# A change to a kernel

A Trainium2 kernel in Tile. Each change is traced through the code before it is run; then its result is given, and at the end why.

## The inputs

From the reference program:

~~~python
D_MODEL = 2048
BATCH = 1
SEQ = 256
DEPTH = 1
N_MIXERS = 2
N_HEADS = 16
HEAD_DIM = D_MODEL // N_HEADS
MOBA_BLOCK = 256
MOBA_TOPK = 3
Q_CHUNK = 64
CONV_WIDTH = 31
N_GROUPS = 4
EXPERTS_PER_GROUP = 8
TOP_K_EXPERTS = 2
D_EXPERT = D_MODEL // 4
LN_EPS = 1e-5
NEG_INF = -1e30
DEEPNORM_ALPHA = (2.0 * DEPTH) ** 0.25
DEEPNORM_BETA = (8.0 * DEPTH) ** -0.25
N_ATTN_LAYERS = (DEPTH + N_MIXERS - 1) // N_MIXERS
N_CONV_LAYERS = DEPTH // N_MIXERS
kernel_name = "hybrid_moba_conformer_hmoe_deepnorm"
_drawn_inputs = setup_inputs
def setup_inputs(seed: int = 0) -> dict:
    key = jax.random.key(seed)
    ks = jax.random.split(key, 24)
    D, F, G, E = D_MODEL, D_EXPERT, N_GROUPS, EXPERTS_PER_GROUP
    f32 = jnp.float32
    nrm = lambda k, shape, s: jax.random.normal(k, shape, f32) * s
    ones_n = lambda k, shape: 1.0 + 0.02 * jax.random.normal(k, shape, f32)
    qkv_scale = jnp.concatenate([jnp.ones((2 * D,), f32), jnp.full((D,), DEEPNORM_BETA, f32)])
    return {
        "x": jax.random.normal(ks[0], (BATCH, SEQ, D), f32),
        "attn_w_qkv": nrm(ks[1], (N_ATTN_LAYERS, D, 3 * D), D ** -0.5) * qkv_scale,
        "attn_w_o": nrm(ks[2], (N_ATTN_LAYERS, D, D), DEEPNORM_BETA * D ** -0.5),
        "conv_w_pw1": nrm(ks[3], (N_CONV_LAYERS, D, 2 * D), D ** -0.5),
        "conv_b_pw1": nrm(ks[4], (N_CONV_LAYERS, 2 * D), 0.02),
        "conv_w_dw": nrm(ks[5], (N_CONV_LAYERS, CONV_WIDTH, D), CONV_WIDTH ** -0.5),
        "conv_b_dw": nrm(ks[6], (N_CONV_LAYERS, D), 0.02),
        "conv_ln_g": ones_n(ks[7], (N_CONV_LAYERS, D)),
        "conv_ln_b": nrm(ks[8], (N_CONV_LAYERS, D), 0.02),
        "conv_w_pw2": nrm(ks[9], (N_CONV_LAYERS, D, D), DEEPNORM_BETA * D ** -0.5),
        "mix_ln_g": ones_n(ks[10], (DEPTH, D)),
        "mix_ln_b": nrm(ks[11], (DEPTH, D), 0.02),
        "moe_w_grp": nrm(ks[12], (DEPTH, D, G), D ** -0.5),
        "moe_b_grp": nrm(ks[13], (DEPTH, G), 0.01),
        "moe_w_rt": nrm(ks[14], (DEPTH, D, G, E), D ** -0.5),
        "moe_b_rt": nrm(ks[15], (DEPTH, G, E), 0.01),
        "moe_w_gate": nrm(ks[16], (DEPTH, G, E, D, F), D ** -0.5),
        "moe_w_up": nrm(ks[17], (DEPTH, G, E, D, F), D ** -0.5),
        "moe_w_down": nrm(ks[18], (DEPTH, G, E, F, D), DEEPNORM_BETA * F ** -0.5),
        "ffn_ln_g": ones_n(ks[19], (DEPTH, D)),
        "ffn_ln_b": nrm(ks[20], (DEPTH, D), 0.02),
    }
def setup_inputs(seed=0):
    import zlib
    import numpy as np
    out = dict(_drawn_inputs(seed))
    spreads = {}
    factors = {'moe_b_grp': 25.932, 'moe_b_rt': 29.125, 'ffn_ln_g': 8.497, 'ffn_ln_b': 8.367}
    for name, (base, spread) in spreads.items():
        noise = np.random.default_rng([zlib.crc32(name.encode()), seed]).standard_normal(out[name].shape)
        drawn = base * np.exp(spread * noise) if base else spread * noise
        out[name] = __import__('jax').numpy.asarray(drawn.astype(out[name].dtype))
    for name, factor in factors.items():
        out[name] = (out[name] * factor).astype(out[name].dtype)
    return out
~~~

## The kernel

This version passes the check below. Parts that the changes do not touch are left out, as marked.

~~~python
from contextlib import ExitStack, nullcontext
import concourse.bass as bass
import concourse.tile as tile
from concourse import mybir
from concourse._compat import with_exitstack
from concourse.masks import make_identity
F32 = mybir.dt.float32
F32R = mybir.dt.float32r
BF16 = mybir.dt.bfloat16
I32 = mybir.dt.int32
AF = mybir.ActivationFunctionType
ALU = mybir.AluOpType
AX = mybir.AxisListType
P = 128
D = 2048
NT = 2
NCH = D // P
GRP = 4
# ... lines 19 to 37 stand in the diff
    def __call__(self):
        self.n += 1
        return self.items[(self.n - 1) % len(self.items)]
@with_exitstack
def hybrid_kernel(ctx: ExitStack, tc: tile.TileContext, x, w_qkv, w_o, ln1_g, ln1_b, w_grp, b_grp,
                  w_rt, b_rt, w_gate, w_up, w_down, ln2_g, ln2_b, out):
    nc = tc.nc
    cst = ctx.enter_context(tc.tile_pool(name="cst", bufs=1))
    big = ctx.enter_context(tc.tile_pool(name="big", bufs=1))
    sm = ctx.enter_context(tc.tile_pool(name="sm", bufs=2))
    pp = ctx.enter_context(tc.tile_pool(name="pp", bufs=1, space=bass.MemoryType.PSUM))
    def slot(i, shape, name, dt=F32):
        return big.tile(shape, dt, name=name, tag=f"s{i}")
    def bank(i, shape, name, dt=F32):
        return pp.tile(shape, dt, name=name, tag=f"b{i}")
    x_v = x[0].rearrange("(tt p) d -> tt p d", p=P)
    xs = [slot(S_X[tt], [P, D], f"xs{tt}") for tt in range(NT)]
    ring1 = Rot(S_RING)
    def load_x(j):
        for tt in range(NT):
            nc.sync.dma_start(out=xs[tt][:, j * 512:(j + 1) * 512], in_=x_v[tt][:, j * 512:(j + 1) * 512])
    def load_w(w, j, col, width, name, pieces=1):
        nch = D // width
        t = slot(ring1(), [P, nch, width], name)
        src = w[0].rearrange("(j c p) n -> j p c n", c=nch, p=P)[j]
# ... lines 63 to 70 left out
    ident = cst.tile([P, P], F32, name="ident")
    make_identity(nc, ident)
    tmp = slot(S_TMP, [P, D], "tmp")
    dist = tmp[:, 0:384]
    wr = tmp[:, 384:960].rearrange("p (c r) -> p c r", c=NCH)
    gw = tmp[:, 960:1536].rearrange("p (c r) -> p c r", c=NCH)
    ones = tmp[:, 1536:1664]
    brow = tmp[0:1, 1664:1664 + NR]
    gbs = tmp[:, 1728:1728 + 2 * NR].rearrange("p (i r) -> p i r", i=2)
    gbn = tmp[:, 1856:1856 + 2 * NCH].rearrange("p (i c) -> p i c", i=2)
    dist_i = sm.tile([P, 384], I32, name="dist_i", tag="pr")
    nc.gpsimd.iota(dist_i[:, 0:128], pattern=[[1, 128]], base=0, channel_multiplier=-1)
    nc.gpsimd.iota(dist_i[:, 128:384], pattern=[[1, 256]], base=-128, channel_multiplier=-1)
    nc.gpsimd.tensor_copy(dist, dist_i)
    nc.gpsimd.affine_select(out=dist[:, 0:128], in_=dist[:, 0:128], pattern=[[-1, 128]],
# ... lines 86 to 100 stand in the diff
    def transpose_x(c2):
        pt = bank(tb(), [P, 2, 256], f"xt{c2}")
        for cc in range(2):
            for tt in range(NT):
                c = 2 * c2 + cc
                nc.tensor.transpose(pt[:, cc, tt * P:(tt + 1) * P], xs[tt][:, c * P:(c + 1) * P], ident)
        i, k = divmod(2 * c2, 8)
        nc.scalar.copy(xh[i][:, k:k + 2, :], pt)
        nc.vector.tensor_sub(xl[i][:, k:k + 2, :], pt, xh[i][:, k:k + 2, :].bitcast(F32))
    ws = Rot(S_WS)
    def split_w(wt, half, name, pieces=1):
        nch, width = wt.shape[1:]
        t = slot(ws(), [P, 2, nch // 2, width], name, F32R)
        src = wt[:, half * nch // 2:(half + 1) * nch // 2, :]
        for i in range(pieces):
# ... lines 116 to 128 left out
        return tc.manual_schedule(engines={mybir.EngineType.Activation, mybir.EngineType.DVE, mybir.EngineType.PE})
    def project(g):
        qk = slot(S_QK[g % 2], [P, 2, 4, 256], f"qk{g}")
        v = vall[:, g % 2]
        for part in range(3):
            with first_order() if g == part == 0 else nullcontext():
# ... lines 135 to 137 left out
                for j in range(4):
                    wt = first[j] if g == 0 and part == 0 else load_w(w_qkv, j, part * D + g * 512, 512, f"w{g}_{part}_{j}")
                    for half in range(2):
# ... lines 141 to 143 left out
                        for cc in range(2):
                            c = 4 * j + 2 * half + cc
                            i, k = divmod(c, 8)
                            st, sp = c == 0, c == NCH - 1
# ... lines 148 to 166 left out
    def head(g, hh, qk, v):
# ... lines 168 to 171 left out
        pr = sm.tile([P, 384], F32, name=f"pr{h}", tag="pr")
        nc.vector.scalar_tensor_tensor(pr, dist, 2.0 ** (-(h + 1) / 2.0), s, op0=ALU.mult, op1=ALU.add)
        st = sm.tile([P, 3, 2], F32, name=f"st{h}", tag="st")
        for tt in range(NT):
# ... lines 176 to 179 left out
        for tt in range(NT):
# ... lines 181 to 184 left out
        ptv = sm.tile([P, 384], F32, name=f"ptv{h}", tag="ptv")
# ... lines 186 to 193 left out
    for g in range(4):
# ... lines 195 to 197 left out
        if g == 0:
            nc.sync.dma_start(out=wr[:, :, 0:GRP], in_=w_grp[0].rearrange("(c p) g -> p c g", p=P))
            nc.sync.dma_start(out=wr[:, :, GRP:NR], in_=w_rt[0].rearrange("(c p) g e -> p c (g e)", p=P))
            gb16 = cst.tile([NCH, 4, P], F32, name="gb16")
            gbp = cst.tile([P, 2, 4, 4], F32, name="gbp")
# ... lines 203 to 209 left out
            ones_b = cst.tile([P, P], BF16, name="ones_b")
# ... lines 211 to 220 left out
            iota1, desc32 = iotas[:, 0:CAP], iotas[:, CAP:]
            before = cst.tile([P, EPG, EPG], F32, name="before")
# ... lines 223 to 225 left out
            eps_t = cst.tile([P, 1], F32, name="eps_t")
            nc.gpsimd.memset(eps_t, EPS)
        if g == 1:
            gbt = bank(6, [P, 2, NCH], "gbt")
            for i in range(2):
                nc.tensor.transpose(gbt[:, i, :], gb16[:, i, :], ident[:NCH, :NCH])
            nc.vector.tensor_copy(gbn, gbt)
            nc.gpsimd.tensor_mul(gw, wr, gbn[:, 0, :].unsqueeze(2).to_broadcast([P, NCH, NR]))
            nc.gpsimd.tensor_mul(wr, wr, gbn[:, 1, :].unsqueeze(2).to_broadcast([P, NCH, NR]))
            nc.vector.tensor_reduce(gbs[:, 0, :], gw.rearrange("p c e -> p e c"), axis=AX.X, op=ALU.add)
            nc.vector.tensor_reduce(gbs[:, 1, :], wr.rearrange("p c e -> p e c"), axis=AX.X, op=ALU.add)
            gb_ps = bank(7, [P, 2, NR], "gb_ps")
            nc.tensor.matmul(gb_ps[:, 0, :], ones, gbs[:, 0, :], start=True, stop=True)
            nc.tensor.matmul(gb_ps[:, 1, :], ones, gbs[:, 1, :], start=True, stop=False)
# ... lines 240 to 245 stand in the diff
        return cst.tile([P, NT, *shape], dt, name=name)
    mv, rstd, nmr, negmu, lg = t2("mv", 2), t2("rstd"), t2("nmr"), t2("negmu"), t2("lg", NR)
    def moments(tt):
        nc.vector.bn_aggr(mv[:, tt, :], stats[:, tt].rearrange("p n s -> p (n s)"))
        nc.vector.tensor_scalar_mul(negmu[:, tt:tt + 1], mv[:, tt, 0:1], -1.0)
    order = ExitStack()
    blocks = [(0, 512), (512, 512), (1024, 512), (1536, 256), (1792, 256)]
    stats = cst.tile([P, NT, len(blocks), 6], F32, name="stats")
    tb = Rot([4, 5])
    for n, (col, width) in enumerate(blocks):
        ps = [bank(accb(), [P, 512], f"wo{n}_{i}") for i in range(2)]
        nch = D // width
        for j in range(NCH // nch):
            wt = load_w(w_o, j, col, width, f"wow{n}_{j}")
# ... lines 260 to 268 left out
        cs = slice(col, col + width)
        final = n == len(blocks) - 1
        if final:
            order.enter_context(tc.manual_schedule(
                engines={mybir.EngineType.DVE, mybir.EngineType.Activation, mybir.EngineType.Pool}))
        for tt in range(NT):
# ... lines 275 to 278 left out
        for c in range(col // P, (col + width) // P, 2):
            rt = sm.tile([P, NT, 2, P], F32, name=f"rts{c}", tag="ptv")
# ... lines 281 to 285 left out
            for tt in range(NT):
                for cc in range(2):
                    nc.tensor.transpose(pts[tt][:, cc], xs[tt][:, (c + cc) * P:(c + cc + 1) * P], ident)
            if final:
                for tt in range(NT):
                    nc.scalar.activation(rstd[:, tt:tt + 1], mv[:, tt, 1:2], AF.Sqrt, bias=eps_t)
                    nc.scalar.copy(rt[:, tt], pts[tt])
            else:
                nc.scalar.copy(rt, pt)
            for tt in range(NT):
                for cc in range(2):
                    nc.tensor.matmul(lps[tt], rt[:, tt, cc], gw[:, c + cc, :], start=c + cc == 0, stop=c + cc == NCH - 1)
    for tt in range(NT):
        i = slice(tt, tt + 1)
        nc.vector.reciprocal(rstd[:, i], rstd[:, i])
        nc.vector.tensor_mul(nmr[:, i], negmu[:, i], rstd[:, i])
# ... lines 302 to 322 stand in the diff
        return a.to_broadcast([P, NT, *shape])
    lgg = lg[:, :, 0:GRP]
    lge = lg[:, :, GRP:NR].rearrange("p t (g e) -> p t g e", g=GRP)
    gm, tg, mx, ohg = t2("gm"), t2("tg", GRP), t2("mx"), t2("ohg", GRP)
    nc.vector.tensor_reduce(gm, lgg, axis=AX.X, op=ALU.max)
    nc.vector.tensor_tensor(tg, lgg, bc(gm, GRP), op=ALU.is_equal)
    nc.vector.tensor_mul(tg, tg, desc32[:, 0:GRP].unsqueeze(1).to_broadcast([P, NT, GRP]))
    nc.vector.tensor_reduce(mx, tg, axis=AX.X, op=ALU.max)
    nc.vector.tensor_tensor(ohg, tg, bc(mx, GRP), op=ALU.is_equal)
    le, rk8, sel8 = t2("le", EPG), t2("rk8", EPG), t2("sel8", EPG)
    pick = sm.tile([P, NT, GRP, EPG], F32, name="pick", tag="pr")
    nc.vector.tensor_mul(pick, lge, bc(ohg, GRP, EPG))
    nc.vector.tensor_reduce(le, pick.rearrange("p t g e -> p t e g"), axis=AX.X, op=ALU.add)
    ge = sm.tile([P, 2, NT, EPG, EPG], F32, name="ge", tag="pr")
    gt, eq = ge[:, 0], ge[:, 1]
    vj = le.unsqueeze(2).to_broadcast([P, NT, EPG, EPG])
    vi = bc(le, EPG, EPG)
    nc.vector.tensor_tensor(eq, vj, vi, op=ALU.is_equal)
    nc.vector.tensor_tensor(gt, vj, vi, op=ALU.is_gt)
    nc.vector.tensor_mul(eq, eq, before.unsqueeze(1).to_broadcast([P, NT, EPG, EPG]))
    nc.vector.tensor_add(gt, gt, eq)
    nc.vector.tensor_reduce(rk8, gt, axis=AX.X, op=ALU.add)
    nc.vector.tensor_scalar(sel8, rk8, 2.0, None, op0=ALU.is_lt)
# ... lines 346 to 352 stand in the diff
    rank1 = t2("rank1", NE)
# ... lines 354 to 433 stand in the diff
            c = 4 * n + i
# ... lines 435 to 468 stand in the diff
        nc.vector.tensor_sub(le0, le, bc(mx, EPG))
        nc.vector.tensor_sub(eg, lgg, bc(gm, GRP))
        nc.scalar.activation(le0, le0, AF.Exp)
        nc.scalar.activation(eg, eg, AF.Exp)
        nc.vector.tensor_mul(le0, le0, sel8)
        nc.vector.tensor_reduce(es, le0, axis=AX.X, op=ALU.add)
        nc.vector.tensor_reduce(den, eg, axis=AX.X, op=ALU.add)
        nc.vector.tensor_mul(den, den, es)
        nc.vector.reciprocal(den, den)
# ... lines 478 to 512 stand in the diff
                                skip_runtime_bounds_check_because="512 choices in passes of 64 leave at most 7")
        with tc.For_i(0, n_pass, 1, iteration_sync="staggered"):
            pk = sm.tile([P, 4, NE], F32, name="pk", tag="ptv")
            pi = sm.tile([P, 2], F32, name="pi", tag="gs")
            pe = sm.tile([P, 1], I32, name="pe", tag="st")
            nc.vector.scalar_tensor_tensor(pk[:, 0], left, 0.0, desc32, op0=ALU.is_gt, op1=ALU.mult)
            nc.vector.tensor_reduce(pi[:, 0:1], pk[:, 0], axis=AX.X, op=ALU.max)
            nc.vector.tensor_scalar(pk[:, 1], desc32, pi[:, 0:1], None, op0=ALU.is_equal)
            nc.vector.tensor_scalar(pi[:, 1:2], pi[:, 0:1], -1.0, float(NE), op0=ALU.mult, op1=ALU.add)
            nc.vector.tensor_copy(pe, pi[:, 1:2])
            nc.vector.scalar_tensor_tensor(left, pk[:, 1], -float(CAP), left, op0=ALU.mult, op1=ALU.add)
            sg = sm.tile([P, 2, NT], F32, name="sg", tag="st")
            for tt in range(NT):
                nc.vector.tensor_mul(pk[:, 2], rank2[:, tt], pk[:, 1])
                nc.vector.tensor_reduce(sg[:, 0, tt:tt + 1], pk[:, 2], axis=AX.X, op=ALU.add)
# ... lines 528 to 622 stand in the diff
                                               accum_out=sums[:, tt, n:n + 1])
                nc.vector.tensor_scalar_mul(st[:, 1:2], sums[:, tt, n:n + 1], 1.0 / width)
                nc.scalar.activation(cb[:, 0:width], xs[tt][:, cs], AF.Square, scale=-1.0, bias=st[:, 1:2], accum_out=st[:, 2:3])
            else:
                i = 2 * n - ACT_STATS
                nc.vector.tensor_add(xs[tt][:, cs], xs[tt][:, cs], cb[:, 0:width])
                nc.vector.bn_stats(stats2[:, tt, i:i + 2].rearrange("p a s -> p (a s)"), xs[tt][:, cs])
    for n in range(len(blocks)):
        last_down(n)
        if n == 0:
            for i in range(ACT_STATS):
                nc.gpsimd.memset(stats2[:, :, i, 0], float(blocks[i][1]))
            nc.scalar.activation(warm, ht[:, 0, 0:1], AF.Sqrt, scale=0.0)
# ... lines 636 to 638 left out
    def part(tt, n):
        cs = slice(n * 512, (n + 1) * 512)
        return xs[tt][:, cs], g2[:, cs], b2[:, cs]
    def centre(tt, n):
        t, g_, _ = part(tt, n)
        nc.vector.scalar_tensor_tensor(t, t, mv[:, tt, 0:1], g_, op0=ALU.subtract, op1=ALU.mult)
    def scale(tt, n):
        t, _, b_ = part(tt, n)
        nc.vector.scalar_tensor_tensor(t, t, rstd[:, tt:tt + 1], b_, op0=ALU.mult, op1=ALU.add)
        store(tt, n)
    def gain(tt, n):
        t, g_, _ = part(tt, n)
        nc.scalar.activation(t, t, AF.Identity, scale=rstd[:, tt:tt + 1], bias=nmr[:, tt:tt + 1])
        nc.gpsimd.tensor_mul(t, t, g_)
    def shift(tt, n):
        t, _, b_ = part(tt, n)
        nc.vector.tensor_add(t, t, b_)
# ... lines 656 to 683 stand in the diff
def kernel(**inputs):
    import numpy as _np
    import concourse.bacc as _bacc
    import concourse.tile as _tile
    from concourse import mybir as _mybir
    from concourse.bass_utils import run_bass_kernel_spmd as _run
    nc = _bacc.Bacc("TRN2", target_bir_lowering=False, num_devices=1)
    arrays, args = {}, []
    for name in _INS:
        a = _np.ascontiguousarray(inputs[name])
        arrays[f"in_{name}_dram"] = a
        args.append(nc.dram_tensor(f"in_{name}_dram", a.shape, _mybir.dt.from_np(a.dtype), kind="ExternalInput").ap())
    for i, (shape, dtype) in enumerate(_OUTS):
        dt = _mybir.dt.from_np(_np.dtype(dtype))
        args.append(nc.dram_tensor(f"out_{i}_dram", shape, dt, kind="ExternalOutput").ap())
# ... lines 699 to 703 left out
~~~

## The check

Each version is built for the chip and then run in the instruction-level simulator with its race detector on. The run must end, and the outputs must be finite and agree with the reference within bounds. A version can fail by a data race, a semaphore race, a deadlock, NaN or inf, wrong values, a read of memory that it has not written, or a refusal by the build. The simulator fills memory that was never written with NaN and refuses most reads of bytes that still belong to an earlier tile. Tile gives a tile its slot at its first write; tiles of one tag take their slots in the order in which the code first writes them, while other ready work may be reordered; a deadlock over slots is found when the kernel is built. The race detector takes semaphore waits and drains, with what follows from them, as order. Queue order serves between TensorE's matmuls and transposes, except in the row-tile case below; on another engine it does not order a compute instruction's write after an earlier compute instruction's read, whatever the distance. It also counts as data races, when nothing orders them, two engines on one PSUM bank and 32-partition quadrant, reads included; two matmuls from different row tiles of one tiling mode into one bank and quadrant; and two Pool instructions in which different Q7 cores both read or both write the same 16 partitions, the cores being counted from each operand's start partition. A wait on an engine's compute instruction covers its earlier compute instructions. Most reads of SBUF or PSUM bytes last written under another tensor's name are refused, padding included.

## Change 1, to the kernel above

~~~diff
--- before.py
+++ after.py
@@ -19,19 +19,20 @@
 EPG = 8
 NE = GRP * EPG
 NR = GRP + NE
-NQ = NE // 4
+NP = NE // 2
 CAP = 64
 ACT_STATS = 4
-WARM1 = (54, 8)
-LAST_BEFORE = 1
+WARM1 = (108, 16)
+LOOP_AFTER = 2
+LOOP_SLOTS = 4
 MIX = ((1, 2, 3), (2, 3))
 ALPHA = 2.0 ** 0.25
 EPS = 1e-5
 SCALE = P ** -0.5
 S_X, S_XH, S_XL, S_OH, S_OL, S_QK, S_WS = (0, 1), (2, 3), (4, 5), (6, 7), (8, 9), (10, 11), (12, 13, 14)
 S_TMP, S_V, S_RING = 15, 23, tuple(range(16, 23))
-S_XNH, S_XNL, S_XG, S_O2, S_YS = S_XH, S_XL, S_OH, 12, 14
-S_RING2_EARLY, S_RING2_LATE = (10, 11, 23), (8, 9, 13, 15)
+S_XN, S_XG, S_YS = S_OH, 12, 13
+S_EARLY, S_LATE = S_XH + S_XL + S_QK + (S_V,), S_OL + (14, S_TMP)
 class Rot:
     def __init__(self, items):
         self.items, self.n = list(items), 0
@@ -86,15 +87,16 @@
                             compare_op=ALU.is_ge, fill=-1e31, base=0, channel_multiplier=1)
     nc.gpsimd.affine_select(out=dist[:, 128:384], in_=dist[:, 128:384], pattern=[[-1, 256]],
                             compare_op=ALU.is_ge, fill=-1e31, base=128, channel_multiplier=1)
-    zero = tmp[:, 1920:2048].bitcast(BF16)
-    nc.vector.memset(tmp[:, 1920:2048], 0.0)
+    zeros = cst.tile([P, P // 2], F32, name="zeros")
+    nc.vector.memset(zeros, 0.0)
+    zero = zeros.bitcast(BF16)
     def keep_warm(n, b, a):
         t = bank(b, [P, a.shape[1]], f"idle{b}")
         for i in range(n):
             nc.tensor.matmul(t, a[:, 0:P], a, start=i == 0, stop=i == n - 1)
-    keep_warm(18, 0, zero)
+    keep_warm(36, 0, zero)
     warm = cst.tile([P, 1], F32, name="warm")
-    nc.scalar.activation(warm, tmp[:, 1920:1921], AF.Exp)
+    nc.scalar.activation(warm, zeros[:, 0:1], AF.Exp)
     xh = [slot(s, [P, 8, 256], f"xh{i}", F32R) for i, s in enumerate(S_XH)]
     xl = [slot(s, [P, 8, 256], f"xl{i}", F32R) for i, s in enumerate(S_XL)]
     tb = Rot([4, 5, 6, 7])
@@ -240,6 +242,7 @@
             nc.tensor.matmul(gb_ps[:, 1, :], ones[0:1, :], brow, start=False, stop=True)
             gb_bc = cst.tile([P, 2, NR], F32, name="gb_bc")
             nc.vector.tensor_copy(gb_bc, gb_ps)
+            nc.gpsimd.tensor_scalar_mul(gb16[:, 1, :], gb16[:, 1, :], ALPHA)
     nc.scalar.activation(warm, last_st[:, 1, 0:1], AF.Sqrt)
     lps = [bank(6 + tt, [P, NR], f"lps{tt}") for tt in range(NT)]
     def t2(name, *shape, dt=F32):
@@ -302,21 +305,46 @@
         nc.vector.scalar_tensor_tensor(lg[:, tt], gb_bc[:, 0], negmu[:, i], lps[tt], op0=ALU.mult, op1=ALU.add)
         nc.vector.scalar_tensor_tensor(lg[:, tt], lg[:, tt], rstd[:, i], gb_bc[:, 1], op0=ALU.mult, op1=ALU.add)
     keep_warm(WARM1[0], 0, zero)
-    xnh = [slot(s, [P, 4, 4, P], f"xnh{tt}", F32R) for tt, s in enumerate(S_XNH)]
-    xnl = [slot(s, [P, 4, 4, P], f"xnl{tt}", F32R) for tt, s in enumerate(S_XNL)]
-    def halves(n):
-        return [(xs[tt][:, n * 512:(n + 1) * 512], xnh[tt][:, n], xnl[tt][:, n]) for tt in range(NT)]
-    def normalise(n):
-        for tt, (t, high, _) in enumerate(halves(n)):
-            nc.scalar.activation(t, t, AF.Identity, scale=rstd[:, tt:tt + 1], bias=nmr[:, tt:tt + 1])
-            nc.scalar.copy(high, t.rearrange("p (a c) -> p c a", c=4))
-    def rest(n, eng):
-        for t, high, low in halves(n):
-            eng.tensor_sub(low, t.rearrange("p (a c) -> p c a", c=4), high.bitcast(F32))
-    normalise(0)
-    rest(0, nc.gpsimd)
-    normalise(1)
-    rest(1, nc.gpsimd)
+    wg_v = w_gate[0].rearrange("g e (j p c) f -> (g e) j p c f", j=4, c=4)
+    wu_v = w_up[0].rearrange("g e (j p c) f -> (g e) j p c f", j=4, c=4)
+    wd_v = w_down[0].rearrange("g e (k p) d -> (g e) k p d", p=P)
+    wdc_v = w_down[0].rearrange("g e (k p) d -> (g e) p k d", p=P)
+    done = (48 + sum(NCH * w // D for _, w in blocks)) % len(S_RING)
+    ring2 = Rot(S_EARLY + S_RING[done:] + S_RING[:done] + S_LATE)
+    n_ring = len(ring2.items)
+    pieces = []
+    for pr in range(NP):
+        for e in (2 * pr, 2 * pr + 1):
+            for j in range(4):
+                pieces += [(("g", e, j), [wg_v[e, j]]), (("u", e, j), [wu_v[e, j]])]
+        if pr < NP - 1:
+            for k in range(4):
+                pieces += [(("d", e, k), [wd_v[e, k]]) for e in (2 * pr, 2 * pr + 1)]
+    pieces += [(("v", 2, 0), None), (("v", 3, 0), None)]
+    for n, (col, width) in enumerate(blocks):
+        srcs = [wdc_v[e][:, :, col:col + width] for e in (NE - 2, NE - 1)]
+        pieces += [(("l", n, i), [src]) for i, src in enumerate(srcs)] if width == 512 else [(("l", n, 0), srcs)]
+    held, n_used = {}, 0
+    def load(srcs, name, i=None):
+        shape = [P, D] if srcs is None else list(srcs[0].shape) if len(srcs) == 1 else [P, len(srcs), *srcs[0].shape[1:]]
+        t = slot(ring2() if i is None else i, shape, name)
+        for k, src in enumerate(srcs or []):
+            nc.sync.dma_start(out=t if len(srcs) == 1 else t[:, k], in_=src)
+        return t
+    def advance(room=None):
+        while len(held) < len(pieces) and len(held) - n_used < (room or n_ring):
+            key, srcs = pieces[len(held)]
+            held[key] = load(srcs, "w{}{}_{}".format(*key))
+    def used(n, room=None):
+        nonlocal n_used
+        n_used += n
+        advance(room)
+    advance()
+    xn = [slot(s, [P, 4, 4, P], f"xn{tt}") for tt, s in enumerate(S_XN)]
+    for n in range(4):
+        for tt in range(NT):
+            nc.scalar.activation(xn[tt][:, n], xs[tt][:, n * 512:(n + 1) * 512].rearrange("p (a c) -> p c a", c=4),
+                                 AF.Identity, scale=rstd[:, tt:tt + 1], bias=nmr[:, tt:tt + 1])
     def bc(a, *shape):
         while len(a.shape) < len(shape) + 2:
             a = a.unsqueeze(len(a.shape))
@@ -346,7 +374,7 @@
     sel = t2("sel", GRP, EPG, dt=BF16)
     nc.vector.tensor_mul(sel, bc(ohg, GRP, EPG), sel8.unsqueeze(2).to_broadcast([P, NT, GRP, EPG]))
     selv = sel.rearrange("p t g e -> p t (g e)")
-    rps = bank(2, [P, NT + 1, NE], "rps")
+    rps = bank(7, [P, NT + 1, NE], "rps")
     nc.tensor.matmul(rps[:, 0, :], tri_b, selv[:, 0, :], start=True, stop=True)
     nc.tensor.matmul(rps[:, 1, :], ones_b, selv[:, 0, :], start=True, stop=False)
     last_rps = nc.tensor.matmul(rps[:, 1, :], tri_b, selv[:, 1, :], start=False, stop=True)
@@ -354,80 +382,87 @@
     with tc.issue_after(last_rps.ins):
         keep_warm(WARM1[1], 0, zero)
     nc.vector.scalar_tensor_tensor(rank1, rps[:, 0:NT], 1.0, selv, op0=ALU.add, op1=ALU.mult)
-    o2all = slot(S_O2, [P, 2, NT, 4, 2, CAP], "o2all", F32R)
-    def onehots(q, dups=range(2)):
-        o2 = o2all[:, q % 2]
-        for dup in dups:
+    def onehots(p):
+        o2 = sm.tile([P, NT, 2, CAP], F32, name=f"o2_{p}", tag="o2")
+        for tt in range(NT):
+            nc.vector.tensor_tensor(o2[:, tt], iota1.unsqueeze(1).to_broadcast([P, 2, CAP]),
+                                    rank1[:, tt, 2 * p:2 * p + 2].unsqueeze(2).to_broadcast([P, 2, CAP]), op=ALU.is_equal)
+        return o2
+    left = cst.tile([P, NE], F32, name="left")
+    more = cst.tile([P, NE], F32, name="more")
+    passes = cst.tile([P, 1], F32, name="passes")
+    passes_i = cst.tile([P, 1], I32, name="passes_i")
+    rank2 = t2("rank2", NE)
+    def count_passes():
+        nc.vector.tensor_scalar_add(left, rps[:, 2, :], -float(CAP))
+        nc.vector.tensor_scalar(more, left, 0.0, None, op0=ALU.is_gt)
+        for i in range(1, NT * P // CAP - 1):
+            nc.vector.scalar_tensor_tensor(more, left, float(i * CAP), more, op0=ALU.is_gt, op1=ALU.add)
+        nc.vector.tensor_reduce(passes, more, axis=AX.X, op=ALU.add)
+        nc.vector.tensor_copy(passes_i, passes)
+        nc.vector.tensor_scalar_add(rank2, rank1, -float(CAP))
+    sides = (slice(0, CAP), slice(CAP, P))
+    gub, mb, yb = Rot([0, 1]), Rot([2, 3]), (4, 5, 6, 7)
+    def gather(c2, xg, o2, name):
+        m = o2.shape[2] * CAP
+        pg = bank(mb(), [P, 2, m], f"pg{name}_{c2}")
+        for cc in range(2):
+            n, c = divmod(2 * c2 + cc, 4)
             for tt in range(NT):
-                nc.vector.tensor_tensor(o2[:, tt, :, dup], iota1.unsqueeze(1).to_broadcast([P, 4, CAP]),
-                                        rank1[:, tt, 4 * q:4 * q + 4].unsqueeze(2).to_broadcast([P, 4, CAP]), op=ALU.is_equal)
-        return o2
-    wg_v = w_gate[0].rearrange("g e (j p c) f -> (g e) j p c f", j=4, c=4)
-    wu_v = w_up[0].rearrange("g e (j p c) f -> (g e) j p c f", j=4, c=4)
-    wd_v = w_down[0].rearrange("g e (k p) d -> (g e) k p d", p=P)
-    wdc_v = w_down[0].rearrange("g e (k p) d -> (g e) p k d", p=P)
-    gub, gab, cob = Rot([0, 1]), Rot([4, 5]), Rot([6, 7])
-    n_wo = sum(NCH * w // D for _, w in blocks)
-    done = (48 + n_wo) % len(S_RING)
-    ring2 = Rot(S_RING2_EARLY + S_RING[done:] + S_RING[:done] + S_RING2_LATE)
-    def load(src, name, ring=None):
-        t = slot((ring or ring2)(), list(src.shape), name)
-        nc.sync.dma_start(out=t, in_=src)
-        return t
-    def gather(j, xg, o2, ne, name):
-        for c2 in range(2 * j, 2 * j + 2):
-            pg = bank(gab(), [P, 2, ne, CAP], f"pg{name}_{c2}")
-            for cc in range(2):
-                n, c = divmod(2 * c2 + cc, 4)
-                for tt in range(NT):
-                    rhs = o2[:, tt, 0:ne, 0, :]
-                    nc.tensor.matmul(pg[:, cc], xnh[tt][:, n, c, :], rhs, start=tt == 0, stop=False)
-                    nc.tensor.matmul(pg[:, cc], xnl[tt][:, n, c, :], rhs, start=False, stop=tt == 1)
-            for cc in range(2):
-                n, c = divmod(2 * c2 + cc, 4)
-                g_, b_ = gbp[:, 0, n, c:c + 1], gbp[:, 1, n, c:c + 1]
-                if c2 % 2:
-                    nc.vector.tensor_scalar(xg(n, c), pg[:, cc], g_, b_, op0=ALU.mult, op1=ALU.add)
-                else:
-                    nc.scalar.activation(xg(n, c), pg[:, cc], AF.Identity, scale=g_, bias=b_)
-    def slots_of(e, ei, o2, gates, ot=None, rows=slice(0, P)):
-        m = bank(gab(), [P, 512], f"m{e}")
-        dup = [o2[:, tt, ei].rearrange("p a s -> p (a s)").bitcast(F32) for tt in range(NT)]
-        for tt in range(NT):
-            nc.tensor.transpose(m[:, tt * P:(tt + 1) * P], dup[tt], ident)
-        for tt in range(NT):
-            nc.tensor.matmul(m[:, 256:257], dup[tt], gates[:, tt], start=tt == 0, stop=tt == 1)
-        if ot is None:
-            ot = sm.tile([P, 256], F32R, name=f"ot{e}", tag="pr")
-        gs = sm.tile([P, 1], F32, name=f"gs{e}", tag="gs")
-        nc.scalar.copy(ot[rows], m[rows, 0:256])
-        nc.vector.tensor_copy(gs, m[:, 256:257])
+                nc.tensor.matmul(pg[:, cc], xn[tt][:, n, c, :], o2[:, tt].rearrange("p e s -> p (e s)"),
+                                 start=tt == 0, stop=tt == 1)
+        for cc in range(2):
+            n, c = divmod(2 * c2 + cc, 4)
+            g_, b_ = gbp[:, 0, n, c:c + 1], gbp[:, 1, n, c:c + 1]
+            to = xg[:, 2 * c2 + cc].rearrange("p e s -> p (e s)")
+            if c2 % 2:
+                nc.vector.tensor_scalar(to, pg[:, cc], g_, b_, op0=ALU.mult, op1=ALU.add)
+            else:
+                nc.scalar.activation(to, pg[:, cc], AF.Identity, scale=g_, bias=b_)
+    def slots_of(name, o2, gates):
+        m = bank(mb(), [P, 512], f"m{name}")
+        ne = o2.shape[2]
+        rows = ne * CAP
+        flat = [o2[:, tt].rearrange("p e s -> p (e s)") for tt in range(NT)]
+        for tt in range(NT):
+            nc.tensor.transpose(m[0:rows, tt * P:(tt + 1) * P], flat[tt], ident)
+        for tt in range(NT):
+            nc.tensor.matmul(m[0:rows, 256:256 + ne], flat[tt], gates[:, tt], start=tt == 0, stop=tt == 1)
+        ot = sm.tile([P, 256], F32R, name=f"ot{name}", tag="pr")
+        gs = sm.tile([P, 1], F32, name=f"gs{name}", tag="gs")
+        nc.scalar.copy(ot[0:rows], m[0:rows, 0:256])
+        for i in range(ne):
+            nc.vector.tensor_copy(gs[sides[i]], m[sides[i], 256 + i:257 + i])
         return ot, gs
-    def gate_up(e, j, gu, xg, srcs, ring=None):
-        wg, wu = [load(srcs[i][j], f"w{e}_{i}_{j}", ring) for i in range(2)]
+    def gate_up(gu, side, xg, j, wg, wu):
         for c in range(4):
             st, sp = j == 0 and c == 0, j == 3 and c == 3
-            nc.tensor.matmul(gu[0:CAP], xg(j, c), wg[:, c, :], start=st, stop=sp, skip_group_check=True)
-            nc.tensor.matmul(gu[CAP:P], xg(j, c), wu[:, c, :], start=st, stop=sp, skip_group_check=True)
-    def hidden(e, gu, gs, ht=None):
-        hs = sm.tile([P, 512], F32, name=f"hs{e}", tag="ptv")
-        nc.scalar.activation(hs[CAP:P], gu[0:CAP], AF.Silu)
-        nc.vector.scalar_tensor_tensor(hs[CAP:P], hs[CAP:P], gs[CAP:P], gu[CAP:P], op0=ALU.mult, op1=ALU.mult)
-        hp = bank(gab(), [P, 4, CAP], f"hp{e}")
+            for w, to in ((wg, sides[1 - side]), (wu, sides[side])):
+                nc.tensor.matmul(gu[to], xg(4 * j + c), w[:, c, :], start=st, stop=sp, skip_group_check=True)
+    def hidden(gu, side, gs, hs):
+        own, other = sides[side], sides[1 - side]
+        nc.scalar.activation(hs[own], gu[other], AF.Silu)
+        nc.vector.scalar_tensor_tensor(hs[own], hs[own], gs[own], gu[own], op0=ALU.mult, op1=ALU.mult)
+    def transpose_hidden(hs, name, rows=P):
+        hp = bank(mb(), [P, 4, rows], f"hp{name}")
         for k in range(4):
-            nc.tensor.transpose(hp[:, k, :], hs[CAP:P, k * P:(k + 1) * P], ident[CAP:P, CAP:P])
-        if ht is None:
-            ht = sm.tile([P, 4, CAP], F32, name=f"ht{e}", tag="ht")
+            nc.tensor.transpose(hp[:, k, :], hs[0:rows, k * P:(k + 1) * P], ident[0:rows, 0:rows])
+        ht = sm.tile([P, 4, rows], F32, name=f"ht{name}", tag="ptv")
         nc.scalar.copy(ht, hp)
         return ht
-    def add_rows(e, ot, yh, yl, half, col, width, banks=cob):
-        lo = CAP * half
-        for tt in range(NT):
-            cb = bank(banks(), [P, 512], f"cb{e}_{col}_{tt}")
-            lhs = ot[lo:lo + CAP, tt * P:(tt + 1) * P]
-            nc.tensor.matmul(cb[:, 0:width], lhs, yh[lo:lo + CAP], start=True, stop=False)
-            nc.tensor.matmul(cb[:, 0:width], lhs, yl[lo:lo + CAP], start=False, stop=True)
-            nc.vector.tensor_add(xs[tt][:, col:col + width], xs[tt][:, col:col + width], cb[:, 0:width])
+    def split_rows(y, ys, width=512, rows=P):
+        nc.scalar.copy(ys[0:rows, 0, 0:width], y[0:rows, 0:width])
+        nc.vector.tensor_sub(ys[0:rows, 1, 0:width], y[0:rows, 0:width], ys[0:rows, 0, 0:width].bitcast(F32))
+    def scatter(cb, ot, ys, tt, width=512, rows=P):
+        lhs = ot[0:rows, tt * P:(tt + 1) * P]
+        nc.tensor.matmul(cb[:, 0:width], lhs, ys[0:rows, 0, 0:width], start=True, stop=False)
+        nc.tensor.matmul(cb[:, 0:width], lhs, ys[0:rows, 1, 0:width], start=False, stop=True)
+    def add_rows(name, n, ot, ys, rows=P):
+        for tt in range(NT):
+            cb = bank(yb[(2 * n + tt) % 4], [P, 512], f"cb{name}_{n}_{tt}")
+            scatter(cb, ot, ys, tt, rows=rows)
+            t = xs[tt][:, n * 512:(n + 1) * 512]
+            nc.vector.tensor_add(t, t, cb)
     def rows_of(vec, n, b, name):
         t = bank(b, [P, 512], name)
         for i in range(4):
@@ -435,34 +470,15 @@
             nc.tensor.matmul(t[:, i * P:(i + 1) * P], ident[0:NCH, c:c + 1].to_broadcast([NCH, P]), gb16[:, vec, :],
                              start=True, stop=True)
         return t
-    def residual(after):
-        with tc.issue_after(after):
-            for n in range(4):
-                cs = slice(n * 512, (n + 1) * 512)
-                g_ = rows_of(0, n, cob(), f"g1_{n}")
-                b_ = rows_of(1, n, cob(), f"b1_{n}")
-                for tt in range(NT):
-                    nc.vector.scalar_tensor_tensor(xs[tt][:, cs], xs[tt][:, cs], ALPHA, g_, op0=ALU.mult, op1=ALU.mult)
-                    nc.vector.scalar_tensor_tensor(xs[tt][:, cs], b_, ALPHA, xs[tt][:, cs], op0=ALU.mult, op1=ALU.add)
-    def down(e, ht, ot, srcs, ring=None):
-        y = [bank(2 + i, [P, 512], f"y{e}_{i}") for i in range(2)]
-        for k in range(4):
-            wd = load(srcs[2][k], f"wd{e}_{k}", Rot([S_YS]) if e == 0 and k == 3 else ring)
-            for n in (0, 2, 1, 3):
-                lo = CAP * (n // 2)
-                last = nc.tensor.matmul(y[n % 2][lo:lo + CAP], ht[:, k, :], wd[:, n * 512:(n + 1) * 512],
-                                 start=k == 0, stop=k == 3, skip_group_check=True)
-        if e == 0:
-            residual(last.ins)
-        ys = slot(S_YS, [P, 2, 2, 512], f"ys{e}", F32R)
-        for i in range(2):
-            nc.scalar.copy(ys[:, 0, i], y[i])
-            nc.vector.tensor_sub(ys[:, 1, i], y[i], ys[:, 0, i].bitcast(F32))
-        for n in (0, 2, 1, 3):
-            add_rows(e, ot, ys[:, 0, n % 2], ys[:, 1, n % 2], n // 2, n * 512, 512)
-    def new_xg(q):
-        t = [slot(s, [P, 8, 4, CAP], f"xg{q}_{i}") for i, s in enumerate(S_XG)]
-        return t, lambda n, c: t[n // 2][:, 4 * (n % 2) + c]
+    arstd = t2("arstd")
+    def residual(n):
+        cs = slice(n * 512, (n + 1) * 512)
+        g_ = rows_of(0, n, yb[(2 * n) % 4], f"g1_{n}")
+        b_ = rows_of(1, n, yb[(2 * n + 1) % 4], f"b1_{n}")
+        for tt in range(NT):
+            i = slice(tt, tt + 1)
+            nc.vector.scalar_tensor_tensor(xs[tt][:, cs], xs[tt][:, cs], negmu[:, i], g_, op0=ALU.add, op1=ALU.mult)
+            nc.vector.scalar_tensor_tensor(xs[tt][:, cs], xs[tt][:, cs], arstd[:, i], b_, op0=ALU.mult, op1=ALU.add)
     def gates():
         le0, eg, es, den = t2("le0", EPG), t2("eg", GRP), t2("es"), t2("den")
         nc.vector.tensor_reduce(mx, le, axis=AX.X, op=ALU.max)
@@ -478,35 +494,8 @@
         nc.vector.tensor_mul(le0, le0, bc(den, EPG))
         gate = t2("gate", GRP, EPG)
         nc.vector.tensor_mul(gate, bc(ohg, GRP, EPG), le0.unsqueeze(2).to_broadcast([P, NT, GRP, EPG]))
+        nc.vector.tensor_scalar_mul(arstd, rstd, ALPHA)
         return gate.rearrange("p t g e -> p t (g e)")
-    o2 = onehots(0, (0,))
-    xgt, xg_all = new_xg(0)
-    gu0 = bank(gub(), [P, 512], "gu0")
-    for j in range(4):
-        gather(j, xg_all, o2, 4, 0)
-        gate_up(0, j, gu0, lambda n, c: xg_all(n, c)[:, 0], (wg_v[0], wu_v[0], wd_v[0]))
-        if j < 2:
-            normalise(j + 2)
-            rest(j + 2, nc.vector)
-        if j == 0:
-            onehots(0, (1,))
-        if j == 1:
-            gatef = gates()
-    order.close()
-    for tt in range(NT):
-        nc.tensor.matmul(rps[:, 2, :], ones_b, selv[:, tt, :], start=tt == 0, stop=tt == 1)
-    left = cst.tile([P, NE], F32, name="left")
-    more = cst.tile([P, NE], F32, name="more")
-    passes = cst.tile([P, 1], F32, name="passes")
-    passes_i = cst.tile([P, 1], I32, name="passes_i")
-    rank2 = t2("rank2", NE)
-    nc.vector.tensor_scalar_add(left, rps[:, 2, :], -float(CAP))
-    nc.vector.tensor_scalar(more, left, 0.0, None, op0=ALU.is_gt)
-    for i in range(1, NT * P // CAP - 1):
-        nc.vector.scalar_tensor_tensor(more, left, float(i * CAP), more, op0=ALU.is_gt, op1=ALU.add)
-    nc.vector.tensor_reduce(passes, more, axis=AX.X, op=ALU.add)
-    nc.vector.tensor_copy(passes_i, passes)
-    nc.vector.tensor_scalar_add(rank2, rank1, -float(CAP))
     def further_passes(free):
         ring = Rot(free[1:])
         n_pass = nc.values_load(passes_i[0:1, 0:1], min_val=0, max_val=8,
@@ -528,95 +517,114 @@
                 nc.vector.tensor_mul(pk[:, 3], gatef[:, tt], pk[:, 1])
                 nc.vector.tensor_reduce(sg[:, 1, tt:tt + 1], pk[:, 3], axis=AX.X, op=ALU.add)
                 nc.vector.scalar_tensor_tensor(rank2[:, tt], pk[:, 1], -float(CAP), rank2[:, tt], op0=ALU.mult, op1=ALU.add)
-            o2x = o2all[:, NQ % 2]
-            for dup in range(2):
-                for tt in range(NT):
-                    nc.vector.tensor_scalar(o2x[:, tt, 0, dup], iota1, sg[:, 0, tt:tt + 1], None, op0=ALU.is_equal)
+            o2x = sm.tile([P, NT, 1, CAP], F32, name="o2x", tag="o2")
+            for tt in range(NT):
+                nc.vector.tensor_scalar(o2x[:, tt, 0], iota1, sg[:, 0, tt:tt + 1], None, op0=ALU.is_equal)
             er = nc.sync.value_load(pe[0:1, 0:1], min_val=0, max_val=NE - 1)
             one = bass.ds(er, 1)
-            held = slot(free[0], [P, D], "held")
-            xgx = held[:, 0:1024].rearrange("p (n c s) -> p n c s", n=4, c=4)
-            htx = held[:, 1024:1280].rearrange("p (k s) -> p k s", k=4)
-            srcs = ([wg_v[one, j].rearrange("o p c f -> p (o c) f") for j in range(4)],
-                    [wu_v[one, j].rearrange("o p c f -> p (o c) f") for j in range(4)],
-                    [wd_v[one, k].rearrange("o p d -> p (o d)") for k in range(4)])
-            ot, gs = slots_of("x", 0, o2x, sg[:, 1, :].unsqueeze(2))
+            spare = slot(free[0], [P, D], "spare")
+            xgx = spare[:, 0:1024].rearrange("p (n e s) -> p n e s", n=NCH, e=1)
+            ysx = spare[:, 1024:2048].rearrange("p (a c) -> p a c", a=2).bitcast(F32R)
+            ot, gs = slots_of("x", o2x, sg[:, 1, :].unsqueeze(2))
             gu = bank(gub(), [P, 512], "gux")
+            hs = sm.tile([P, 512], F32, name="hsx", tag="ptv")
+            for c2 in range(8):
+                gather(c2, xgx, o2x, "x")
             for j in range(4):
-                gather(j, lambda n, c: xgx[:, n, c].unsqueeze(1), o2x, 1, "x")
-                gate_up("x", j, gu, lambda n, c: xgx[:, n, c], srcs, ring)
-            down("x", hidden("x", gu, gs, htx), ot, srcs, ring)
-    hts = []
-    for e in range(NE):
-        q, ei = divmod(e, 4)
-        srcs = (wg_v[e], wu_v[e], wd_v[e])
-        if e:
-            gu0 = bank(gub(), [P, 512], f"gu{e}")
-            if e == NE - 2:
-                g2, b2 = (slot(ring2(), [P, D], name) for name in ("g2", "b2"))
-                ring2 = Rot([ring2() for _ in ring2.items[2:]])
+                wg, wu = [load([v[one, j].rearrange("o p c f -> p (o c) f")], f"x{i}_{j}", ring())
+                          for i, v in enumerate((wg_v, wu_v))]
+                gate_up(gu, 0, lambda c: xgx[:, c, 0], j, wg, wu)
+            hidden(gu, 0, gs, hs)
+            ht = transpose_hidden(hs, "x", CAP)
+            y = [bank(yb[n], [P, 512], f"yx_{n}") for n in range(4)]
+            for k in range(4):
+                wd = load([wd_v[one, k].rearrange("o p d -> p (o d)")], f"xd_{k}", ring())
                 for n in range(4):
-                    for vec, t in ((2, g2), (3, b2)):
-                        nc.scalar.copy(t[:, n * 512:(n + 1) * 512], rows_of(vec, n, gab(), f"r2_{n}_{vec}"))
+                    nc.tensor.matmul(y[n][0:CAP], ht[:, k, :], wd[:, n * 512:(n + 1) * 512], start=k == 0, stop=k == 3,
+                                     skip_group_check=True)
+            for n in range(4):
+                split_rows(y[n], ysx, rows=CAP)
+                add_rows("x", n, ot, ysx, CAP)
+    ys_all = slot(S_YS, [P, 2, 2, 512], "ys_all", F32R)
+    o2 = onehots(0)
+    xg = slot(S_XG, [P, NCH, 2, CAP], "xg0")
+    for c2 in range(8):
+        gather(c2, xg, o2, 0)
+    gatef = gates()
+    for tt in range(NT):
+        nc.tensor.matmul(rps[:, 2, :], ones_b, selv[:, tt, :], start=tt == 0, stop=tt == 1)
+    count_passes()
+    order.enter_context(tc.manual_schedule(engines={mybir.EngineType.PE, mybir.EngineType.SP}))
+    rest = None
+    for p in range(NP):
+        gu = [bank(gub(), [P, 512], f"gu{p}_{i}") for i in range(2)]
+        hs = sm.tile([P, 512], F32, name=f"hs{p}", tag="ptv")
+        for side in range(2):
+            e = 2 * p + side
             for j in range(4):
-                gate_up(e, j, gu0, lambda n, c: xg_all(n, c)[:, ei], srcs)
-        if e == NE - 1:
-            last_wd = []
-            def load_last(col, width):
-                if width == 512:
-                    last_wd.append([load(wdc_v[i][:, :, col:col + width], f"wd{i}_{col}") for i in (e - 1, e)])
-                else:
-                    t = slot(ring2(), [P, 2, 4, width], f"wd{col}")
-                    last_wd.append([t[:, 0], t[:, 1]])
-                    for i in range(2):
-                        nc.sync.dma_start(out=t[:, i], in_=wdc_v[e - 1 + i][:, :, col:col + width])
-            for col, width in blocks[:LAST_BEFORE]:
-                load_last(col, width)
-            further_passes([ring2() for _ in range(4)])
-            for col, width in blocks[LAST_BEFORE:]:
-                load_last(col, width)
-        if e < NE - 2:
-            ot, gs = slots_of(e, ei, o2, gatef[:, :, e:e + 1])
+                gate_up(gu[side], side, lambda c: xg[:, c, side], j, held["g", e, j], held["u", e, j])
+                used(2, n_ring - (LOOP_SLOTS if p == LOOP_AFTER else 0))
+                if p == 0 and side == 0:
+                    residual(j)
+                if side == 0 and rest is not None:
+                    rest(j)
+                if p == NP - 1 and side == 1:
+                    for vec in (2, 3):
+                        nc.scalar.copy(held["v", vec, 0][:, j * 512:(j + 1) * 512], rows_of(vec, j, yb[vec], f"r2_{j}_{vec}"))
+            if side == 0:
+                ot, gs = slots_of(p, o2, gatef[:, :, 2 * p:2 * p + 2])
+            hidden(gu[side], side, gs, hs)
+        if p + 1 < NP:
+            o2 = onehots(p + 1)
+            xg = slot(S_XG, [P, NCH, 2, CAP], f"xg{p + 1}")
+            for c2 in range(8):
+                gather(c2, xg, o2, p + 1)
+                if c2 == 5:
+                    ht = transpose_hidden(hs, p)
         else:
-            if e == NE - 2:
-                ot = sm.tile([P, 256], F32R, name="ot_last", tag="pr")
-            lo = CAP * (e - NE + 2)
-            _, gs = slots_of(e, ei, o2, gatef[:, :, e:e + 1], ot, slice(lo, lo + CAP))
-        ht = hidden(e, gu0, gs)
-        if ei == 2 and q + 1 < NQ:
-            o2_next = onehots(q + 1)
-        if ei == 3 and q + 1 < NQ:
-            o2 = o2_next
-            xgt, xg_all = new_xg(q + 1)
-            for j in range(4):
-                gather(j, xg_all, o2, 4, q + 1)
-        if e < NE - 2:
-            down(e, ht, ot, srcs)
-        else:
-            hts.append(ht)
+            ht = transpose_hidden(hs, p)
+        if p == NP - 1:
+            break
+        y = [bank(yb[n], [P, 512], f"y{p}_{n}") for n in range(4)]
+        for k in range(4):
+            for n in range(4):
+                for side in range(2):
+                    nc.tensor.matmul(y[n][sides[side]], ht[:, k, sides[side]], held["d", 2 * p + side, k][:, n * 512:(n + 1) * 512],
+                                     start=k == 0, stop=k == 3, skip_group_check=True)
+            used(2, n_ring - (LOOP_SLOTS if p == LOOP_AFTER else 0))
+        def rest(n, p=p, y=y, ot=ot):
+            ys = ys_all[:, n % 2]
+            split_rows(y[n], ys)
+            add_rows(p, n, ot, ys)
+        if p == LOOP_AFTER:
+            for n in range(4):
+                rest(n)
+            rest = None
+            further_passes([ring2() for _ in range(LOOP_SLOTS)])
+            ring2.n -= LOOP_SLOTS
+            advance()
     out_v = out[0].rearrange("(tt p) d -> tt p d", p=P)
     stats2 = stats.rearrange("p t n (h s) -> p t (n h) s", h=2)[:, :, 0:10 - ACT_STATS]
     sums = stats[:, :, 4, 0:4]
-    yb, last_cob, lys = Rot([2, 3]), Rot([6, 7, 0, 1]), []
+    g2, b2 = held["v", 2, 0], held["v", 3, 0]
+    last_y, last_cob, lys = Rot([4, 5]), Rot([6, 7, 0, 1]), []
     def last_down(n):
         col, width = blocks[n]
-        y = bank(yb(), [P, 512], f"y{e}_{n}")
+        y = bank(last_y(), [P, 512], f"y{p}_{n}")
+        wd = [held["l", n, i] for i in range(2)] if width == 512 else [held["l", n, 0][:, i] for i in range(2)]
         for k in range(4):
             for i in range(2):
-                nc.tensor.matmul(y[CAP * i:CAP * i + CAP, 0:width], hts[i][:, k, :], last_wd[n][i][:, k, :], start=k == 0,
+                nc.tensor.matmul(y[sides[i], 0:width], ht[:, k, sides[i]], wd[i][:, k, :], start=k == 0,
                                  stop=k == 3, skip_group_check=True)
-        ys = slot((S_XNH + S_XNL)[n % 4], [P, 2, 512], f"ys{e}_{n}", F32R)
-        nc.scalar.copy(ys[:, 0, 0:width], y[:, 0:width])
-        nc.vector.tensor_sub(ys[:, 1, 0:width], y[:, 0:width], ys[:, 0, 0:width].bitcast(F32))
+        ys = slot((*S_XN, S_XG, S_YS)[n % 4], [P, 2, 512], f"ys{p}_{n}", F32R)
+        split_rows(y, ys, width)
         lys.append(ys)
     def last_add(n):
         col, width = blocks[n]
         cs, ys = slice(col, col + width), lys[n]
         for tt in range(NT):
-            cb = bank(last_cob(), [P, 512], f"cb{e}_{col}_{tt}")
-            lhs = ot[:, tt * P:(tt + 1) * P]
-            nc.tensor.matmul(cb[:, 0:width], lhs, ys[:, 0, 0:width], start=True, stop=False)
-            nc.tensor.matmul(cb[:, 0:width], lhs, ys[:, 1, 0:width], start=False, stop=True)
+            cb = bank(last_cob(), [P, 512], f"cb{p}_{col}_{tt}")
+            scatter(cb, ot, ys, tt, width)
             if n < ACT_STATS:
                 st = stats2[:, tt, n]
                 nc.vector.scalar_tensor_tensor(xs[tt][:, cs], cb[:, 0:width], 1.0, xs[tt][:, cs], op0=ALU.mult, op1=ALU.add,
@@ -656,28 +664,28 @@
         store(tt, n)
     def store(tt, n):
         nc.sync.dma_start(out=out_v[tt][:, n * 512:(n + 1) * 512], in_=xs[tt][:, n * 512:(n + 1) * 512])
-    with tc.manual_schedule(engines={mybir.EngineType.DVE, mybir.EngineType.Activation, mybir.EngineType.Pool}):
-        for tt in range(NT):
-            nc.vector.bn_aggr(mv[:, tt, :], stats2[:, tt].rearrange("p n s -> p (n s)"))
-            nc.scalar.activation(rstd[:, tt:tt + 1], mv[:, tt, 1:2], AF.Sqrt, bias=eps_t)
-        centre(0, 0)
-        for tt in range(NT):
-            i = slice(tt, tt + 1)
-            nc.vector.reciprocal(rstd[:, i], rstd[:, i])
-            nc.vector.scalar_tensor_tensor(nmr[:, i], mv[:, tt, 0:1], -1.0, rstd[:, i], op0=ALU.mult, op1=ALU.mult)
-        for tt in range(NT):
-            for n in MIX[tt]:
-                gain(tt, n)
-        scale(0, 0)
-        todo = [(tt, n) for tt in range(NT) for n in MIX[tt]]
-        for tt in range(NT):
-            for n in [n for n in range(tt == 0, 4) if n not in MIX[tt]]:
-                centre(tt, n)
-                scale(tt, n)
-                if todo:
-                    shift(*todo.pop(0))
-        for tt, n in todo:
-            shift(tt, n)
+    for tt in range(NT):
+        nc.vector.bn_aggr(mv[:, tt, :], stats2[:, tt].rearrange("p n s -> p (n s)"))
+        nc.scalar.activation(rstd[:, tt:tt + 1], mv[:, tt, 1:2], AF.Sqrt, bias=eps_t)
+    centre(0, 0)
+    for tt in range(NT):
+        i = slice(tt, tt + 1)
+        nc.vector.reciprocal(rstd[:, i], rstd[:, i])
+        nc.vector.scalar_tensor_tensor(nmr[:, i], mv[:, tt, 0:1], -1.0, rstd[:, i], op0=ALU.mult, op1=ALU.mult)
+    for tt in range(NT):
+        for n in MIX[tt]:
+            gain(tt, n)
+    scale(0, 0)
+    todo = [(tt, n) for tt in range(NT) for n in MIX[tt]]
+    for tt in range(NT):
+        for n in [n for n in range(tt == 0, 4) if n not in MIX[tt]]:
+            centre(tt, n)
+            scale(tt, n)
+            if todo:
+                shift(*todo.pop(0))
+    for tt, n in todo:
+        shift(tt, n)
+    order.close()
 _INS = ['x', 'attn_w_qkv', 'attn_w_o', 'mix_ln_g', 'mix_ln_b', 'moe_w_grp', 'moe_b_grp', 'moe_w_rt', 'moe_b_rt',
         'moe_w_gate', 'moe_w_up', 'moe_w_down', 'ffn_ln_g', 'ffn_ln_b']
 _OUTS = [((1, 256, 2048), 'float32')]
~~~

### Trace

1. Inventory, in diff order.
- Constants: 18-slot weight ring from `S_EARLY`, `S_RING`, `S_LATE`; `S_XN` = slots 6,7; `S_XG` = 12; `S_YS` = 13; `LOOP_AFTER = 2`.
- `zeros` in `cst` replaces the zeros in `tmp`; twice as many `keep_warm` matmuls, each half as wide.
- `gb16[:, 1]` is scaled by `ALPHA` on Pool.
- `pieces`/`held`/`advance`/`used` issue the loads; `xn` is F32.
- `rps` moves from bank 2 to bank 7.
- `onehots` uses tag "o2"; `gather`, `slots_of`, `gate_up`, `hidden`, `transpose_hidden`, `split_rows`, `scatter`, `add_rows` work on expert pairs. Banks: `gub` 0,1; `mb` 2,3; `yb` = 4,5,6,7.
- `residual(n)` works from raw `xs`, with `arstd`.
- `further_passes` moves after pair 2 and uses `spare`.
- Main loop over 16 pairs; `rest` is deferred into the next pair; manual order is extended to PE and SP.
- Tail: `last_down` banks 4,5; closing `manual_schedule` replaced by `order.close()`.

2. Ring arithmetic. `S_EARLY` = 2,3,4,5,10,11,23 (7), `S_RING` 7, `S_LATE` = 8,9,14,15 (4), so `n_ring` = 18. The first `advance()` takes 18 pieces. It includes slot 15, which holds `tmp`; the last printed readers there are the `gw[:, c + cc, :]` matmuls, written earlier. `zero` has left `tmp`, so no later name reads slot 15. Each weight piece is 2048 fp32 = 8192 B, a slot.

3. Does the ring outrun its users? Each `used(2)` follows the matmuls on both pieces. In pair 2 the room is 14, so outstanding pieces go 18, 16, 14 and then stay at 14; the next four slots are idle for the loop. `ring2.n -= LOOP_SLOTS` rewinds and `advance()` refills. At pair 15's start the 18 outstanding are 16 gate/up pieces plus `v2` and `v3`; the 8 "l" pieces follow during side 0 and do not wrap onto the `v` slots. Balanced.

4. `residual`: (x − mu)·g, then ·(ALPHA·rstd) + ALPHA·b. `nc.gpsimd.tensor_scalar_mul(gb16[:, 1, :], ..., ALPHA)` supplies the last factor, after the transposes into `gbt`. Each DVE instruction has one PSUM tensor. The lines that write `gbp` are left out; the value looks right if it is loaded in the `g == 0` block that allocates it. `negmu` is not overwritten before the residual.

5. `rps` in bank 7: `lps[1]` also lived there, and its last reader is the `lg` instruction before. `rps` is read by `rank1` and by `count_passes`; the next bank-7 tile is `b1_1` in `residual(1)`, written later. That reuse is ordered.

6. Shapes. `pg` is [128, 2, 128] = 1 KiB. `xg` is 16·2·64·4 = 8192 B. `hp` is 4·128·4 = 2 KiB, one bank. `ht` and `hs` are 2 KiB in tag "ptv". In `slots_of`, expert 2p has rows 0:64 and 2p+1 has rows 64:128, and `gs[sides[i]]` takes column 256+i on those rows. In `gate_up` side 0 puts up in rows 0:64 and gate in 64:128, side 1 the reverse, as `hidden` reads. All contractions start at row 0 with 128 rows, except the 64-row ones in the loop, also at row 0.

7. Two-buffer tags. "ptv": hs0, ht0, hs1, ht1; `ht0`'s last reader is the down projection before `hs1`. "o2": `o2_3` lives across the loop and `o2x` takes the other buffer. "pr": `ot{p}` is written after `rest(3)` has read `ot{p-1}`. None jams.

8. PSUM tags b4 to b7 have one buffer (`pp`, `bufs=1`). Pair 0's down projection writes `y = [bank(yb[n], ...) for n in range(4)]`: y0 in b4, y1 in b5, y2 in b6, y3 in b7, all four live. They are read only by `split_rows(y[n], ys)` in `rest(n)`, run in pair 1, side 0, after `gate_up` j = n.

9. Where does `rest` put its product? `add_rows` uses `bank(yb[(2 * n + tt) % 4], ...)`.
- `rest(0)`: cb_0_0 in b4, cb_0_1 in b5.
- `rest(1)`: cb_1_0 in b6, cb_1_1 in b7.
- `rest(2)`: b4, b5. `rest(3)`: b6, b7.
When `rest(0)` runs, `split_rows(y[0])` has released b4, so cb_0_0 can go. But b5 still belongs to y1, whose readers are the ScalarE copy and DVE `tensor_sub` of `rest(1)`, later in the code.

10. Is that only a delay? `order` is still open from the final `w_o` block with DVE, Activation and Pool, and the new `enter_context` adds PE and SP. If these engines keep code order, DVE must do `tensor_add(t, t, cb)` for cb_0_1 before `tensor_sub` on y1; the add needs the cb_0_1 matmul, the matmul needs b5, and b5 needs that `tensor_sub`. A closed cycle.

11. Could a free order escape, should nested manual scopes not combine as supposed? The `rest(1)` split could run early, as it writes `ys_all[:, 1]`, and free b5. Next, cb_1_1 needs b7, so y3 must be split first. The split of y3 writes `ys_all[:, 3 % 2]` = `ys_all[:, 1]`, which must wait until `scatter` for cb_1_1 has read the y1 halves there. So cb_1_1 waits for y3's split and y3's split waits for cb_1_1. No reordering removes this.

12. The dynamic loop has the same shape, tighter: `ysx` is a single buffer; cb `x_0_1` wants b5 held by `yx_1`, whose split overwrites `ysx` that cb `x_0_1` must read. A second cycle, independent of the first.

13. Remaining places. The last pair breaks before its down projection; `last_down` uses b4, b5 and `last_cob` 6,7,0,1, with no overlap of live tiles seen. `ysx`, bitcast to F32R, is written by a ScalarE copy under that dtype. The tail's DVE, ScalarE and Pool instructions are unchanged. No operand illegality shows in the printed lines.

14. Weighing: steps 9 to 11 give a wait cycle over PSUM slots that holds on every schedule, first at pair 0's deferred `rest`. Slots are resolved while the kernel is built, before any value, race or NaN could appear. The forecast is a deadlock over the banks of `yb`, reported at the build.

Verdict before the run: it deadlocks (chance of passing: 4 in 100).

### Result

The version deadlocked.

~~~text
DeadlockException: Deadlock detected!
Tile cb0_0_1_4358 (needed by I-4359, InstMatmult from kernel.py::458) is waiting for a slot of tag 'b5' of pool 'pp' (bufs=1); all of that tag's slots are held by y0_1_4286.
Tile wd2_2_4370 (needed by I-4371, InstDMACopy from kernel.py::332) is waiting for a slot of tag 's18' of pool 'big' (bufs=1); all of that tag's slots are held by wg2_1_4176.
If the tiles on a line above must be live at the same time, raise bufs= for their tag or give some of them another tag.
  line 707, in kernel: with _tile.TileContext(nc) as tc:
~~~

## Trying a fix

Steps 8 to 11 found it: `cb0_0_1` wants b5, held by `y0_1`; step 12 gives the loop's twin. The s18 line follows: `wd2_2` waits for `wg2_1`, whose matmuls queue behind the stuck scatter. `add_rows` needs the one bank its own split frees, `yb[n]`, for both halves.

~~~diff
--- before.py
+++ after.py
@@ -460,5 +460,5 @@
     def add_rows(name, n, ot, ys, rows=P):
         for tt in range(NT):
-            cb = bank(yb[(2 * n + tt) % 4], [P, 512], f"cb{name}_{n}_{tt}")
+            cb = bank(yb[n], [P, 512], f"cb{name}_{n}_{tt}")
             scatter(cb, ot, ys, tt, rows=rows)
             t = xs[tt][:, n * 512:(n + 1) * 512]
~~~

The split of `y[n]` precedes both scatters and releases `yb[n]`; the second product waits only for the first `tensor_add`, so neither the pairs nor the loop form a cycle. The next pair's `y` tiles come after `rest(3)`. No memory is added, and the 18-slot ring balances on recount. What remains is a fault the build had not reached: the dynamic loop under manual order or the moved `further_passes`. A pass is more likely than not. Chance of passing: 72 in 100.

The patched version was refused by the build.

~~~text
DOES NOT COMPILE: [INTERNAL_ERROR] [NCC_INLA001] Unhandled exception with message: === BIR verification failed ===
Reason: Instruction output is consumed by FP32r matmult I-5120 but is not rounded to FP32r
Instruction: I-4981
Opcode: Activation
Instruction Source: (Activation: I-4981)Source Kernel "kernel:"File "kernel.py",line 421
Output index: 0
Argument AP:
Access Pattern: [[2048,128],[1,64]]
Offset: 0
Memory Location: {spare_4964}@SB<0,129856>(128x8192)#Internal DebugInfo: <spare_4964||[128, 2048]>
~~~

### A second try, on top of the first

The first try's cause held: the slot deadlock is gone, and the build now reaches a verifier fault that it hid. I-4981 is an `activation` at kernel.py line 421 that writes 64 columns at offset 0 of `spare_4964` as fp32: by shape and offset, `gather`'s first output into `xgx`. I-5120, likely the loop's scatter, consumes F32R from `ysx`, columns 1024 to 2047 of that same `spare`. The bytes are disjoint, but the report names the whole 128x8192 location, so here the rounded operand must not share a tile with the unrounded `xgx` writes. The change set this off by carving `ysx` from `spare` with `.bitcast(F32R)`. `ys_all` is declared F32R, receives only `split_rows` output, and is idle there: all four `rest(n)` of pair 2 run before `further_passes`. So moving `ysx` there is right. No other printed tile mixes both uses this way.

~~~diff
--- before.py
+++ after.py
@@ -525,5 +525,5 @@
             spare = slot(free[0], [P, D], "spare")
             xgx = spare[:, 0:1024].rearrange("p (n e s) -> p n e s", n=NCH, e=1)
-            ysx = spare[:, 1024:2048].rearrange("p (a c) -> p a c", a=2).bitcast(F32R)
+            ysx = ys_all[:, 0]
             ot, gs = slots_of("x", o2x, sg[:, 1, :].unsqueeze(2))
             gu = bank(gub(), [P, 512], "gux")
~~~

`spare` then holds only fp32 `xgx`, and both halves that the loop's scatter reads are rounded on write. `ys_all[:, 0]` has the same [128, 2, 512] shape, takes no new memory, and is assigned before `further_passes` is called; the closure sees it. Each split waits for the previous scatter, which holds only its own bank, so no cycle returns. The simulator has not run yet: a race or wrong value in the moved loop is the remaining risk. Chance of passing: 79 in 100.

The patched version passed the check.

The run confirms both edits together: the slots resolve, the verifier accepts the build and the outputs agree; no chip was used. The patch cures both faults. Step 12's loop cycle was not tested alone. Given up is an overlap: both `cb` tiles of one `n` share `yb[n]`, so the second product waits for the first `tensor_add`. The first try's "needs the one bank" is too strong: by the code `mb()` is another place, though that was not run. The second edit changes no value: `ysx` was written under F32R in `spare` too, on bytes that `xgx` does not touch. What it meets is the verifier's rule for the build. In the loop `ys_all[:, n % 2]` would alternate the halves.

## Why change 1 failed

The deciding rule, that a one-buffer tag's slot must be released before its next tile is written, comes from the message. The replaced kernel kept `y` in banks 2 and 3 and `cb` in 6 and 7, in its tail also in 0 and 1, so the two never shared a tag.

The second fault has its own rule: the build's verifier wants the output that an FP32r matmul consumes to be rounded to FP32r. It raised this against a write to other bytes of the same tile, and was content once the rounded operand had left that tile. That it judges by the whole tile is what these two results support, not a printed statement. Before the change the loop's `down` took `ys` from `slot(S_YS, [P, 2, 2, 512], f"ys{e}", F32R)`, a tile with nothing else in it, while `held` carried only fp32 operands.

On a chip. The build stops while the instructions are being ordered, so no program exists and nothing reaches a chip.

The trace in hindsight. Steps 9 to 11 decided the deadlock. Steps 9 and 11 hold. Step 10 rested on how nested manual scopes combine, and the message points to the order that it supposed: `cb0_0_1` waits for `y0_1`, which is step 10's cycle. In a free order the split of y1 could have run and released b5, and the stop would have come at cb_1_1, as in step 11. Step 11's cycle was not run on its own. Step 12's second cycle is real in the code and was not run alone; the patched version removes it through the same line of `add_rows`.

Step 13 passed over the second fault. It noted that `ysx` is written under F32R, but not that `xgx` is written as fp32 in the same `spare`, and so found that "No operand illegality shows in the printed lines". The verifier refused just that.

One false statement lies off the path: step 6, "All contractions start at row 0 with 128 rows, except the 64-row ones in the loop"; `rows_of` contracts `NCH` = 16 rows. Step 4 rested on left-out `gbp` lines.

To carry over. When a change moves accumulators and scratch products onto the same one-buffer PSUM tags, list for each new product tile which tile still holds its bank and whether that tile's last reader is written before or after the request. If it is written after, ask whether it can run without waiting for the new product, by the engine's kept order or by a buffer that both use. When it packs operands into one spare tile, check too that a part read as F32R shares the tile with no computed result written in plain fp32, as `xgx` was here.
